# Feed-forward entry: PE gate/up matmuls for the first row tile waited half by half and interleaved with the second tile's transposes, and the second row tile's RMS norm reordered on VectorE in both layers

A Trainium2 kernel in raw Bass, reviewed for correctness before it was run.

## The reference

~~~python
import jax, jax.numpy as jnp
from jax import lax
import numpy as np
D_MODEL = 1024
BATCH = 1
SEQ = 256
DEPTH = 2
N_A_LAYERS = DEPTH // 2
N_B_LAYERS = DEPTH - N_A_LAYERS
RMS_EPS = 1e-6
RWKV_HEAD = 64
RWKV_HEADS = D_MODEL // RWKV_HEAD
LORA_DECAY = 64
LORA_AAA = 64
LORA_MV = 32
LORA_GATE = 160
LNX_EPS = 64e-5
ATT_HEAD = 64
HEADS_PER_GROUP = D_MODEL // ATT_HEAD
DILATED_GROUPS = ((128, 1), (512, 4), (2048, 16))
N_GROUPS = len(DILATED_GROUPS)
BLOCK = 128
ROPE_THETA = 10000.0
Q_WIDTH = N_GROUPS * HEADS_PER_GROUP * ATT_HEAD
O_WIDTH = HEADS_PER_GROUP * ATT_HEAD
D_FF = -(-8 * D_MODEL // (3 * 256)) * 256
kernel_name = "yoco_rwkv7_dilated_window_hybrid"
def rms_norm(x, g):
    x32 = x.astype(jnp.float32)
    y = x32 * lax.rsqrt(jnp.mean(x32 * x32, axis=-1, keepdims=True) + RMS_EPS)
    return (y * g.astype(jnp.float32)).astype(x.dtype)
def rope_tables(seq):
    inv = ROPE_THETA ** (-jnp.arange(0, ATT_HEAD, 2, dtype=jnp.float32) / ATT_HEAD)
    ang = jnp.arange(seq, dtype=jnp.float32)[:, None] * inv[None, :]
    return jnp.cos(ang), jnp.sin(ang)
def apply_rope(t, cos, sin):
    c = cos[None, :, None, None, :]
    s = sin[None, :, None, None, :]
    t32 = t.astype(jnp.float32)
    t1, t2 = jnp.split(t32, 2, axis=-1)
    return jnp.concatenate([t1 * c - t2 * s, t2 * c + t1 * s], axis=-1).astype(t.dtype)
def swiglu_ffn(x, norm_g, w_gu, w_down):
    h = rms_norm(x, norm_g)
    gate, up = jnp.split(h @ w_gu, 2, axis=-1)
    return (jax.nn.silu(gate) * up) @ w_down
def wkv7_scan(r, w, k, v, a, b):
    Bn, Sn, Hn, Nn = r.shape
    def step(state, inp):
        r_t, w_t, k_t, v_t, a_t, b_t = inp
        sa = jnp.einsum('bhij,bhj->bhi', state, a_t)
        state = (state * w_t[:, :, None, :] + sa[..., None] * b_t[:, :, None, :]
                 + v_t[..., None] * k_t[:, :, None, :])
        return state, jnp.einsum('bhij,bhj->bhi', state, r_t)
    xs = tuple(jnp.moveaxis(t, 1, 0) for t in (r, w, k, v, a, b))
    state0 = jnp.zeros((Bn, Hn, Nn, Nn), jnp.float32)
    _, out = lax.scan(step, state0, xs)
    return jnp.moveaxis(out, 0, 1)
def rwkv7_time_mix(x, v_first, norm_g, mu, w_r, w_k, w_v, w0, w1, w2, a0, a1, a2,
                   g1, g2, k_k, k_a, r_k, lnx_g, lnx_b, w_o, v_mix):
    Bn, Sn, Dn = x.shape
    f32 = jnp.float32
    h = rms_norm(x, norm_g)
    dx = jnp.pad(h, ((0, 0), (1, 0), (0, 0)))[:, :-1] - h
    xr, xw, xk, xv, xa, xg = (h + dx * mu[i] for i in range(6))
    r = xr @ w_r
    w = -jax.nn.softplus(-(w0 + jnp.tanh(xw @ w1) @ w2)) - 0.5
    k = xk @ w_k
    v = xv @ w_v
    if v_mix is None:
        v_first = v
    else:
        v0, v1, v2 = v_mix
        v = v + (v_first - v) * jax.nn.sigmoid(v0 + (xv @ v1) @ v2)
    a = jax.nn.sigmoid(a0 + (xa @ a1) @ a2)
    g = jax.nn.sigmoid(xg @ g1) @ g2
    heads = lambda t: t.astype(f32).reshape(Bn, Sn, RWKV_HEADS, RWKV_HEAD)
    kk = heads(k * k_k)
    kk = kk / jnp.maximum(jnp.sqrt(jnp.sum(kk * kk, axis=-1, keepdims=True)), 1e-12)
    k = k * (1.0 + (a - 1.0) * k_a)
    rh, kh, vh, ah = heads(r), heads(k), heads(v), heads(a)
    decay = jnp.exp(-jnp.exp(heads(w)))
    o = wkv7_scan(rh, decay, kh, vh, -kk, kk * ah)
    mean = jnp.mean(o, axis=-1, keepdims=True)
    var = jnp.mean(jnp.square(o - mean), axis=-1, keepdims=True)
    o = (o - mean) * lax.rsqrt(var + LNX_EPS)
    o = o.reshape(Bn, Sn, Dn) * lnx_g.astype(f32) + lnx_b.astype(f32)
    bonus = jnp.sum(rh * kh * r_k.astype(f32), axis=-1, keepdims=True) * vh
    y = (o + bonus.reshape(Bn, Sn, Dn)) * g.astype(f32)
    return y.astype(x.dtype) @ w_o, v_first
def dilated_window_attention(q, k, v, window, dilation):
    Bn, Sn, Hn, Dh = q.shape
    span = window // dilation
    L = Sn // dilation
    nblk = -(-L // BLOCK)
    Lp = nblk * BLOCK
    def to_blocks(t):
        t = t.reshape(Bn, L, dilation, Hn, Dh).transpose(0, 2, 1, 3, 4)
        t = jnp.pad(t, ((0, 0), (0, 0), (0, Lp - L), (0, 0), (0, 0)))
        return t.reshape(Bn, dilation, nblk, BLOCK, Hn, Dh)
    def with_prev(t):
        prev = jnp.pad(t, ((0, 0), (0, 0), (1, 0), (0, 0), (0, 0), (0, 0)))[:, :, :-1]
        return jnp.concatenate([prev, t], axis=3)
    qb = to_blocks(q)
    kc = with_prev(to_blocks(k))
    vc = with_prev(to_blocks(v))
    s = jnp.einsum('brnqhd,brnkhd->brnhqk', qb, kc,
                   preferred_element_type=jnp.float32) * (Dh ** -0.5)
    qi = jnp.arange(BLOCK)[:, None]
    kj = jnp.arange(2 * BLOCK)[None, :]
    dist = qi + BLOCK - kj
    nb = jnp.arange(nblk)[:, None, None]
    valid = (dist >= 0) & (dist <= span) & ((nb > 0) | (kj >= BLOCK))
    s = jnp.where(valid[None, None, :, None, :, :], s, -jnp.inf)
    m = jnp.max(s, axis=-1, keepdims=True)
    p = jnp.exp(s - m)
    den = jnp.sum(p, axis=-1, keepdims=True)
    o = jnp.einsum('brnhqk,brnkhd->brnqhd', p, vc.astype(jnp.float32))
    o = o / jnp.swapaxes(den, 3, 4)
    lse = jnp.swapaxes((m + jnp.log(den))[..., 0], 3, 4)
    o = o.reshape(Bn, dilation, Lp, Hn, Dh)[:, :, :L].transpose(0, 2, 1, 3, 4).reshape(Bn, Sn, Hn, Dh)
    lse = lse.reshape(Bn, dilation, Lp, Hn)[:, :, :L].transpose(0, 2, 1, 3).reshape(Bn, Sn, Hn)
    return o, lse
def shared_kv(x, kv_norm_g, w_kv, k_norm_g, cos, sin):
    Bn, Sn, _ = x.shape
    h = rms_norm(x, kv_norm_g)
    kv = (h @ w_kv).reshape(Bn, Sn, 2, N_GROUPS, HEADS_PER_GROUP, ATT_HEAD)
    k = apply_rope(rms_norm(kv[:, :, 0], k_norm_g[:, None, :]), cos, sin)
    return k, kv[:, :, 1]
def dilated_mixer(x, k_sh, v_sh, cos, sin, norm_g, w_q, q_norm_g, w_o):
    Bn, Sn, _ = x.shape
    h = rms_norm(x, norm_g)
    q = (h @ w_q).reshape(Bn, Sn, N_GROUPS, HEADS_PER_GROUP, ATT_HEAD)
    q = apply_rope(rms_norm(q, q_norm_g[:, None, :]), cos, sin)
    outs, lses = [], []
    for gi, (window, dilation) in enumerate(DILATED_GROUPS):
        o, l = dilated_window_attention(q[:, :, gi], k_sh[:, :, gi], v_sh[:, :, gi], window, dilation)
        outs.append(o)
        lses.append(l)
    alpha = jax.nn.softmax(jnp.stack(lses), axis=0)
    o = jnp.einsum('gbsh,gbshd->bshd', alpha, jnp.stack(outs))
    return o.reshape(Bn, Sn, O_WIDTH).astype(x.dtype) @ w_o
def setup_inputs(seed: int = 0) -> dict:
    key = jax.random.key(seed)
    ks = iter(jax.random.split(key, 64))
    D, NA, NB = D_MODEL, N_A_LAYERS, N_B_LAYERS
    nrm = lambda shape, scale: jax.random.normal(next(ks), shape, jnp.float32) * scale
    gain = lambda shape: 1.0 + nrm(shape, 0.02)
    return {
        "x": nrm((BATCH, SEQ, D), 1.0),
        "a_norm_g": gain((NA, D)),
        "a_mu": jax.random.uniform(next(ks), (NA, 6, D), jnp.float32),
        "a_w_r": nrm((NA, D, D), D ** -0.5),
        "a_w_k": nrm((NA, D, D), D ** -0.5),
        "a_w_v": nrm((NA, D, D), D ** -0.5),
        "a_w0": jax.random.uniform(next(ks), (NA, D), jnp.float32, -6.5, -1.5),
        "a_w1": nrm((NA, D, LORA_DECAY), D ** -0.5),
        "a_w2": nrm((NA, LORA_DECAY, D), 0.1 * LORA_DECAY ** -0.5),
        "a_a0": nrm((NA, D), 0.1),
        "a_a1": nrm((NA, D, LORA_AAA), D ** -0.5),
        "a_a2": nrm((NA, LORA_AAA, D), 0.5 * LORA_AAA ** -0.5),
        "a_v0": nrm((NA - 1, D), 0.1),
        "a_v1": nrm((NA - 1, D, LORA_MV), D ** -0.5),
        "a_v2": nrm((NA - 1, LORA_MV, D), 0.5 * LORA_MV ** -0.5),
        "a_g1": nrm((NA, D, LORA_GATE), D ** -0.5),
        "a_g2": nrm((NA, LORA_GATE, D), LORA_GATE ** -0.5),
        "a_k_k": 0.85 + nrm((NA, D), 0.05),
        "a_k_a": 1.0 + nrm((NA, D), 0.05),
        "a_r_k": -0.04 + nrm((NA, RWKV_HEADS, RWKV_HEAD), 0.02),
        "a_lnx_g": gain((NA, D)),
        "a_lnx_b": nrm((NA, D), 0.01),
        "a_w_o": nrm((NA, D, D), D ** -0.5),
        "kv_norm_g": gain((D,)),
        "w_kv": nrm((D, 2 * Q_WIDTH), D ** -0.5),
        "k_norm_g": gain((N_GROUPS, ATT_HEAD)),
        "b_norm_g": gain((NB, D)),
        "b_w_q": nrm((NB, D, Q_WIDTH), D ** -0.5),
        "b_q_norm_g": gain((NB, N_GROUPS, ATT_HEAD)),
        "b_w_o": nrm((NB, O_WIDTH, D), O_WIDTH ** -0.5),
        "f_norm_g": gain((DEPTH, D)),
        "f_w_gu": nrm((DEPTH, D, 2 * D_FF), D ** -0.5),
        "f_w_down": nrm((DEPTH, D_FF, D), D_FF ** -0.5),
    }
def reference(x, a_norm_g, a_mu, a_w_r, a_w_k, a_w_v, a_w0, a_w1, a_w2, a_a0, a_a1, a_a2,
              a_v0, a_v1, a_v2, a_g1, a_g2, a_k_k, a_k_a, a_r_k, a_lnx_g, a_lnx_b, a_w_o,
              kv_norm_g, w_kv, k_norm_g, b_norm_g, b_w_q, b_q_norm_g, b_w_o,
              f_norm_g, f_w_gu, f_w_down):
    cos, sin = rope_tables(x.shape[1])
    v_first = None
    k_sh = v_sh = None
    for layer in range(DEPTH):
        if layer < N_A_LAYERS:
            i = layer
            v_mix = None if i == 0 else (a_v0[i - 1], a_v1[i - 1], a_v2[i - 1])
            y, v_first = rwkv7_time_mix(
                x, v_first, a_norm_g[i], a_mu[i], a_w_r[i], a_w_k[i], a_w_v[i],
                a_w0[i], a_w1[i], a_w2[i], a_a0[i], a_a1[i], a_a2[i], a_g1[i], a_g2[i],
                a_k_k[i], a_k_a[i], a_r_k[i], a_lnx_g[i], a_lnx_b[i], a_w_o[i], v_mix)
            x = x + y
        else:
            j = layer - N_A_LAYERS
            x = x + dilated_mixer(x, k_sh, v_sh, cos, sin, b_norm_g[j], b_w_q[j],
                                  b_q_norm_g[j], b_w_o[j])
        x = x + swiglu_ffn(x, f_norm_g[layer], f_w_gu[layer], f_w_down[layer])
        if layer == N_A_LAYERS - 1:
            k_sh, v_sh = shared_kv(x, kv_norm_g, w_kv, k_norm_g, cos, sin)
    return x
_drawn_inputs = setup_inputs
def setup_inputs(seed=0):
    import zlib
    import numpy as np
    out = dict(_drawn_inputs(seed))
    spreads = {}
    factors = {'a_w1': 8.0,
     'a_w2': 8.0,
     'a_lnx_g': 5.291,
     'a_lnx_b': 8.0,
     'kv_norm_g': 8.0,
     'k_norm_g': 8.0,
     'b_norm_g': 8.0,
     'b_q_norm_g': 8.0,
     'f_norm_g': 2.877}
    for name, (base, spread) in spreads.items():
        noise = np.random.default_rng([zlib.crc32(name.encode()), seed]).standard_normal(out[name].shape)
        drawn = base * np.exp(spread * noise) if base else spread * noise
        out[name] = __import__('jax').numpy.asarray(drawn.astype(out[name].dtype))
    for name, factor in factors.items():
        out[name] = (out[name] * factor).astype(out[name].dtype)
    return out
~~~

## The kernel before

This version passed the check below.

Parts that the change does not touch are left out, as marked.

~~~python
import math
import numpy as np
import concourse.bass as bass
from concourse import mybir
from contextlib import ExitStack
F32 = mybir.dt.float32
I32 = mybir.dt.int32
F32R = mybir.dt.float32r
ALU = mybir.AluOpType
ACT = mybir.ActivationFunctionType
AX = mybir.AxisListType
P = 128
D, T = 1024, 256
KT, RT = D // P, T // P
HD = 64
LW, LG = 64, 160
FF = -(-8 * D // (3 * 256)) * 256
NF = FF // P
GROUPS = ((128, 1), (512, 4), (2048, 16))
NG = len(GROUPS)
KAPPA = math.exp(-0.5)
RMS_EPS, LNX_EPS = 1e-6, 64e-5
LEVELS = 7
QB = 32
NEG = -1e30
SCALE = HD ** -0.5
ROWS = ["mu0", "mu1", "mu2", "mu3", "mu4", "mu5", "w0", "a0", "k_k", "k_a", "r_k", "lnx_g", "lnx_b", "norm_g"]
NR = len(ROWS)
# ... lines 29 to 63 left out
CONSTS = constants()
CAT = {}
# ... lines 66 to 69 left out
NCONST = _at
def program(nc, ins, out):
    ctx = ExitStack()
    with ctx:
        def sb(name, shape, dt=F32):
            return ctx.enter_context(nc.sbuf_tensor(name, shape, dt))
        def sem(name):
            return ctx.enter_context(nc.semaphore(name))
# ... lines 78 to 80 left out
        gain = raws.enter_context(nc.sbuf_tensor("gain", [P, 2, D], F32))
        raws.close()
        vw_hi_ = raws.enter_context(nc.sbuf_tensor("vw_hi", [P, KT * 256], F32R))
        raws.close()
        sb("gain0", [P, D])
        wo_g = ctx.enter_context(nc.sbuf_tensor("wo_g", [P, D], F32R))
# ... lines 87 to 92 left out
        xv_hi_ = ctx.enter_context(nc.sbuf_tensor("xv_hi", [P, KT * T], F32R))
        ring = raws.enter_context(nc.sbuf_tensor("ring", [P, 6144], F32))
        raws.close()
        x_hi = raws.enter_context(nc.sbuf_tensor("x_hi", [P, 3, KT * 256], F32R))
        raws.close()
        sb("ring_head", [P, 5120])
        wo_r = ctx.enter_context(nc.sbuf_tensor("wo_r", [P, 1024], F32R))
        wmix = raws.enter_context(nc.sbuf_tensor("wmix", [P, 4, KT * 256], F32))
        raws.close()
        wmix_low = sb("wmix_low", [P, KT, D], F32R)
        WORK = 24588
# ... lines 104 to 108 left out
        raws.enter_context(nc.sbuf_tensor("under_x_lo", [P, 2 * KT * T], F32))
        x_lo = raws.enter_context(nc.sbuf_tensor("x_lo", [P, 3, KT * T], F32R))
        raws.close()
        first = ExitStack()
        work = first.enter_context(nc.sbuf_tensor("work", [P, WORK], F32))
        w_hi = first.enter_context(nc.sbuf_tensor("w_hi", [P, 2, KT * 256], F32R))
        y_hi, y_lo = (first.enter_context(nc.sbuf_tensor(n, [P, 2, T], F32R)) for n in ("y_hi", "y_lo"))
# ... lines 116 to 127 left out
        bank = [ctx.enter_context(nc.psum_tensor(f"bank{i}", [P, 512], F32)) for i in range(3)]
        wide = ctx.enter_context(nc.psum_tensor("wide", [P, 1024], F32))
        bank += [wide[:, 0:512], wide[:, 512:1024]]
        wide2 = ctx.enter_context(nc.psum_tensor("wide2", [P, 1024], F32))
        bank += [wide2[:, 0:512], wide2[:, 512:1024]]
        bank += [ctx.enter_context(nc.psum_tensor("bank7", [P, 512], F32))]
# ... lines 134 to 142 left out
        M = work[:, 0:8 * 512].rearrange("p (u m t) -> p u m t", u=8, m=4)
# ... lines 144 to 196 left out
        BLK = (slice(0, HD), slice(HD, P))
        QUARTERS = [slice(b * QB, (b + 1) * QB) for b in range(P // QB)]
        PAIRS = ((QUARTERS[0], QUARTERS[1]), (QUARTERS[2], QUARTERS[3]))
        corners = [v.rearrange("p (u t) -> p u t", u=4) for v in (flat_k, kkr.rearrange("p n t -> p (n t)"))]
        NGRP = D // 256
# ... lines 202 to 207 left out
        HALVES = (slice(0, KT * T // 2), slice(KT * T // 2, KT * T))
        WO_BANKS, WO_LAST = (0, 1, 7, 5), (0, 1, 5, 7)
        EARLY = 2
        MB, MK = (3, 4), (2, 5)
        first.close()
        second = ExitStack()
        def sb2(name, shape, dt=F32):
            return second.enter_context(nc.sbuf_tensor(name, shape, dt))
# ... lines 216 to 222 left out
        PASSES = ((0, 0), (0, 1), (1, 0))
        side = rows[:, 0:512].rearrange("p (m t) -> p m t", m=2)
        gsum, usum = rows[:, 512:768], rows[:, 768:1024]
        def gu_bank(b, m):
            return bank[4 + 2 * b + m]
        gus = [wsp[:, 1 - b, :, 0:2048].rearrange("p s (k m n) -> p s k m n", k=KT, m=2) for b in range(2)]
# ... lines 229 to 235 left out
        hkq = ctx.enter_context(nc.sbuf_tensor("hkq", [P, 2, 2, KT * T], F32R))
# ... lines 237 to 243 left out
        wo_h = ctx.enter_context(nc.sbuf_tensor("wo_h", [P, 512], F32R))
        sb("to_hsp", [P, 2 * 2 * 3072 - used - 512])
        oT = ctx.enter_context(nc.sbuf_tensor("oT", [P, KT, T], F32R))
        oT_lo = ctx.enter_context(nc.sbuf_tensor("oT_lo", [P, KT, T], F32R))
# ... lines 248 to 254 left out
        qkg_ = gains.enter_context(nc.sbuf_tensor("qkg", [P, 2, NG, HD], F32))
        qkg = qkg_[:, :, :, :]
        gains.close()
        HALF = KT // 2 * NG * P
        UNITS, RAWS = 6, 3
        EARLY_PIECES = {2: 0, 3: 1, 4: 2, 5: 3}
        wpj = ctx.enter_context(nc.sbuf_tensor("wpj", [P, 2, 2, HALF], F32R))
        NS = T + P
        pr, pT = ([v[:, :, 0:NS] for v in pair] for pair in ((pr0, pr1), (pT0, pT1)))
        OUT_BANKS = (0, 1, 3, 2)
        KEY_BANKS, QUERY_BANKS = (6, 2, 7, 3), (4, 5, 6, 7)
        SUMS, JOIN_TURNS = ((0, 0), (0, 1), (1, 0), (1, 1)), ((0, 0), (1, 0), (0, 1), (1, 1))
        root_of = [small[:, 16 + r:17 + r] for r in range(RT)]
        SCORES = [[bank[b][:, 0:NS] for b in pair] for pair in ((2, 7), (3, 5))]
        OUT = (bank[4][:, 0:P], bank[6][:, 0:P])
        RES = 2 * RT
# ... lines 271 to 276 left out
        QK = ((bank[2], bank[7]), (bank[3], bank[5]))
        rawh = [ring[:, i * HALF:(i + 1) * HALF] for i in range(RAWS)]
        asm = gsm
        MS, MV, RS = ([asm[:, a:a + 6] for a in at] for at in ((16, 40), (24, 52), (32, 58)))
# ... lines 281 to 283 left out
        wo_e = ctx.enter_context(nc.sbuf_tensor("wo_e", [P, 512], F32R))
        slot0, slot1 = (wpj[:, h, :, :].rearrange("p s n -> p (s n)") for h in range(2))
        WO_PIECES = ((0, 0, wo_g[:, :]), (0, 2, wo_r[:, :]), (0, 4, wo_h[:, :]), (0, 5, wo_e[:, :]), (0, 6, hkq[:, 1, 0, 1024:2048]),
# ... lines 287 to 306 left out
        def _(sp):
            for r in range(RT):
                sp.dma_start(x[:, r, :], ins["x"][0][r * P:(r + 1) * P, :]).then_inc(s_x[r], 16)
            def load_gain(i, src):
                sp.dma_start(gain[:, i, :], src.partition_broadcast(P)).then_inc(s_gain[i], 16)
            sp.dma_start(ident, ins["const"][:, 0:P]).then_inc(s_ident_rows, 16)
            sp.dma_start(rows[0:NR, :], ins["rows"]).then_inc(s_ident_rows, 16)
# ... lines 314 to 322 left out
            def load_columns(i, it):
                sp.dma_start(wmix[:, i, :].rearrange("p (k n) -> p k n", k=KT),
                             cols[i][:, :, bass.ds(it * 256, 256)]).then_inc(s_wm[i], 16)
            def load_out(it):
                sp.dma_start(wmix[:, 3, :].rearrange("p (n d) -> p n d", n=2), wo_rows[it]).then_inc(s_wm[3], 16)
# ... lines 328 to 346 left out
            def load_ffn(layer, f, b, n, first):
                gu = ins["f_w_gu"][layer].rearrange("(k p) (m n) -> p m k n", p=P, m=2)
                if not first:
                    sp.wait_ge(S("dve_gu_lo"), n)
                for m in range(2):
                    sp.dma_start(raw[b][:, 0:2048].rearrange("p (k m n) -> p k m n", k=KT, m=2)[:, :, m, :],
# ... lines 353 to 370 left out
            ffn(0)
            sp.wait_ge(S("dve_hn"), 2 * RT)
            load_gain(0, ins["kv_norm_g"])
            load_gain(1, ins["b_norm_g"][0])
# ... lines 375 to 377 left out
            def load_half(p, u, fresh):
# ... lines 379 to 382 left out
                for g in range(NG):
                    sp.dma_start(rawh[u % RAWS].rearrange("p (k g n) -> p k g n", g=NG, n=P)[:, :, g, :],
                                 srcs[u // 2][:, k0:k0 + KT // 2, g, bass.ds(c0, P)]).then_inc(s_raw[u % RAWS], 16)
            sp.wait_ge(S("dve_gu_lo"), NF - 1)
            load_half(0, 0, True)
            sp.wait_ge(S("dve_dn_lo"), NF - 1)
            load_half(0, 1, True)
            sp.wait_ge(S("dve_gu_lo"), NF)
            sp.wait_ge(S("dve_dn_lo"), NF)
            load_half(0, 2, True)
# ... lines 393 to 413 left out
        def _(pe):
# ... lines 415 to 419 left out
            def turn_rows(src, n0, tiles=range(RT)):
                for r in tiles:
                    pe.wait_ge(S(src[1]), n0 + r + 1)
                    for j in range(2):
# ... lines 424 to 426 left out
                        m.then_inc(S("pe_turned"), 1)
            def turn_half_rows(n0, r):
                for j in range(2):
                    pe.wait_ge(S("dve_hn"), n0 + 2 * r + j + 1)
                    for q in range(4):
                        k = 4 * j + q
# ... lines 433 to 496 left out
            def turn_output(it, chunks=range(2), b=2):
# ... lines 498 to 501 left out
                m.then_inc(S("pe_on"), 1)
            def product_o(it, tiles=range(RT), done=0, halves_=range(2)):
                if it < NGRP:
                    pe.wait_ge(S("dve_mix_lo"), it * 6)
# ... lines 506 to 724 left out
                        u = 2 * n + h
                        hh = slice(h * HD, (h + 1) * HD)
                        o = hcols(bank[6], u)
                        mm(o, M[:, 4 + u, 3, :], Vn[:, 1, n, hh], False, False)
                        m = mm(o, M[:, 4 + u, 1, :], UUs[:, 1, n, hh], False, h == 1)
                m.then_inc(S("pe_o"), 1)
            pe.wait_ge(s_wm[1], 16)
            pe.wait_ge(S("dve_xk"), 1)
            project(7, 1, xk, "pe_k", [0])
            pe.wait_ge(S("act_lora"), 4)
            second_rank(0)
            join_gate()
            pe.wait_ge(S("dve_xk"), 2)
            project(7, 1, xk, "pe_k", (1, 2, 3))
            pe.wait_ge(s_const, 16)
            group(0, behind=False)
            for it in range(1, NGRP):
                group(it, ahead=it < NGRP - 1)
            product_o(NGRP, [0])
            keep_clock(1, 4)
            turn_output(NGRP, [1], 3)
            keep_clock(6, 4)
            product_o(NGRP, [1], 1, [0])
            turn_half_rows(0, 0)
            product_o(NGRP, [1], 1, [1])
            def ffn(layer):
                base = layer * NF
                def high_rows(f, b, r):
                    cut = slice(r * P, (r + 1) * P)
                    pe.wait_ge(S("dve_hsp"), 4 * layer + 2 * r + 2)
                    pe.wait_ge(S("act_gu_hi"), f + (base + 1))
                    for m_ in range(2):
                        o = gu_bank(b, m_).rearrange("p (s t) -> p s t", s=2)[:, :, cut]
                        for k in range(KT):
                            mm(o, gus[b][:, 0, k, m_, :], hparts[:, :, k, cut], r == 0 and k == 0, False)
                def low_weights(b, m_, cut=slice(0, T)):
                    for k in range(KT):
                        m = mm(gu_bank(b, m_)[:, cut], gus[b][:, 1, k, m_, :], hparts[:, 0, k, cut], False, k == KT - 1 and cut.stop == T)
                    if cut.stop == T:
                        m.then_inc(S("pe_gu"), 1)
                def gate_up(f, b):
                    pe.wait_ge(S("act_gu_hi"), f + (base + 1))
                    pe.wait_ge(S("dve_us"), f + (base - 1))
                    for m_ in range(2):
                        for k in range(KT):
                            mm(gu_bank(b, m_), gus[b][:, 0, k, m_, :], hparts[:, :, k, :], k == 0, False)
                    pe.wait_ge(S("dve_gu_lo"), f + (base + 1))
                    for m_ in range(2):
                        low_weights(b, m_)
                def down(f, b, first=False, last=False):
                    pe.wait_ge(S("dve_act"), f + (base + 1))
                    pe.wait_ge(S("dve_dn_lo"), f + (base + 1))
                    for r, j in JOIN_TURNS if last and layer == 0 else SUMS:
                        for n, (sa_, sw) in enumerate(PASSES):
                            m = mm(bank[2 * r + j], asp[:, b, sa_, r * P:(r + 1) * P],
                                   dns[b][:, sw, j * 512:(j + 1) * 512], first and n == 0, last and n == 2)
                        if last:
                            m.then_inc(S("pe_sums"), 1)
                    if not last:
                        m.then_inc(S("pe_dn"), 1)
                high_rows(0, 0, 0)
                if layer == 0:
                    pe.wait_ge(S("dve_xadd"), 4 * NGRP)
                high_rows(1, 1, 0)
                if layer == 0:
                    turn_half_rows(0, 1)
                else:
                    turn_half_rows(2 * RT, 1)
                    pe.wait_ge(S("dve_gu_lo"), base + 1)
                    for m_ in range(2):
                        low_weights(0, m_, slice(0, P))
                for f in range(2):
                    high_rows(f, f, 1)
                    pe.wait_ge(S("dve_gu_lo"), f + (base + 1))
                    for m_ in range(2):
                        low_weights(f, m_, slice(P if layer > 0 and f == 0 else 0, T))
                down(0, 0, first=True)
                gate_up(2, 0)
                down(1, 1)
                with pe.Fori(1, NF // 2 - 1) as i:
                    gate_up(2 * i + 1, 1)
                    down(2 * i, 0)
                    gate_up(2 * i + 2, 0)
                    down(2 * i + 1, 1)
                f = NF - 2
                gate_up(f + 1, 1)
                down(f, 0)
                down(f + 1, 1, last=True)
            ffn(0)
            def turn_keys(i):
                r, j = JOIN_TURNS[i]
                pe.wait_ge(S("dve_ahn"), i + 1)
                for q in range(4):
                    k = 4 * j + q
                    m = pe.transpose(bank[KEY_BANKS[2 * r + j]][:, q * P:(q + 1) * P], ahn[:, r, k * P:(k + 1) * P], ident)
                m.then_inc(S("pe_turned"), 1)
            def turn_roots():
                pe.wait_ge(S("pool_rs"), 3 * RT)
                pe.wait_ge(S("dve_aturned"), 4)
                pick = ident.rearrange("p (t c) -> p c t", c=RES)
                for r in range(RT):
                    for e in range(2):
                        for row in range(RT):
                            at = e * HD + row * (HD // RT)
                            m = mm(bank[2][at:at + HD // RT, r:r + 1], pick[:, 2 * r + e, :], small[:, 4 + row:5 + row])
                m.then_inc(S("pe_lora"), 1)
            turn_keys(0)
# ... lines 832 to 841 left out
            def product_out(r, j, ks):
                for k in ks:
                    piece, high = wo_at(j, k)
                    pe.wait_ge(S("dve_wo_lo"), piece + 1)
                    o, cut = bank[OUT_BANKS[2 * r + j]], slice(r * P, (r + 1) * P)
                    mm(o, oT[:, k, cut], high, k == 0, False)
                    mm(o, oT_lo[:, k, cut], high, False, False)
                    m = mm(o, oT[:, k, cut], wmix_low[:, k, j * 512:(j + 1) * 512], False, k == KT - 1)
                if KT - 1 in ks:
                    m.then_inc(S("pe_awo"), 1)
            def heads(p, b):
# ... lines 853 to 922 left out
                A, B = p is not None, b is not None
# ... lines 924 to 962 left out
        def _(act):
            def A(o, i, f, **k):
                return act.activation(o, i, f, **k)
            def squares(n, scratch, rows_ready=None, count=0, tiles=range(RT)):
                for r in tiles:
                    if n == 0:
                        act.wait_ge(s_x[r], 16)
                    if rows_ready:
                        act.wait_ge(S(rows_ready), count + 2 * (r + 1))
                    if n or r:
                        act.wait_ge(S("act_ss"), n * RT + r)
                    A(scratch, x[:, r, :], ACT.Square, accum_out=small[:, r:r + 1]).then_inc(S("act_ss"), 1)
            def half_squares(stage, r, halves_=range(2)):
                for j in halves_:
                    i = 2 * r + j
# ... lines 978 to 988 left out
                    o = ahn2[:, 0, cols] if stage == 1 else squared[:, cols]
                    A(o, x[:, r, cols], ACT.Square, scale=D ** -0.5, accum_out=small[:, 8 + i:9 + i]).then_inc(S("act_hs"), 1)
            squares(0, scratch0, tiles=[0])
            act.wait_ge(s_x[1], 16)
            act.wait_ge(S("act_ss"), 1)
            A(scratch0[:, 0:512], x[:, 1, 0:512], ACT.Square, scale=D ** -0.5, accum_out=small[:, 1:2]).then_inc(S("act_ss"), 1)
            act.wait_ge(S("pool_rs"), 2)
            A(hn[:, 1, 512:D], x[:, 1, 512:D], ACT.Copy, scale=small[:, 5:6]).then_inc(S("act_hn0"), 1)
            act.wait_ge(S("dve_par"), 1)
            for r in range(RT):
# ... lines 999 to 1022 left out
            def group(it, behind=True, ahead=True):
# ... lines 1024 to 1086 left out
                if not ahead:
                    act.dma_start(gain[:, 1, :], ins["f_norm_g"][0].partition_broadcast(P)).then_inc(s_gain[1], 16)
                A(vT, bank[6], ACT.Copy).then_inc(S("act_v"), 1)
                act.wait_ge(S("pe_tk"), it + 1)
# ... lines 1091 to 1147 left out
            def ffn(layer):
# ... lines 1149 to 1157 left out
                def sides(f, b, used=True):
                    for m_ in range(2):
                        act.wait_ge(S("pe_gu"), f * 2 + (2 * base + m_ + 1))
                        if used:
                            act.wait_ge(S("dve_us" if m_ else "dve_gs"), f + base)
                        A(side[:, m_, :], gu_bank(b, m_)[:, T:2 * T], ACT.Copy).then_inc(S("act_side"), 1)
                def silu(f, b):
                    act.wait_ge(S("dve_gs"), f + (base + 1))
# ... lines 1166 to 1234 left out
            act.wait_ge(S("pe_lora"), 4)
            A(small[:, 16:16 + RT], bank[2][:, 0:RT], ACT.Copy).then_inc(S("act_lora"), 1)
            act.wait_ge(S("act_lora"), 6)
            copy_raw(0, 0, 0)
            def heads(p, b, follow=True):
# ... lines 1240 to 1257 left out
                def copy_v(r):
                    act.wait_ge(S("pe_half"), p * (2 * UNITS) + (r + 11))
                    lo, up = BLK
                    def scaled(dst, cols, src, from_):
                        return A(Vs[r][dst, cols].rearrange("p (b n) -> p b n", n=P), src, ACT.Copy, scale=root_of[r][from_, :])
                    def of(part, groups):
                        return bank[r][part, 0:384].rearrange("p (b n) -> p b n", n=P)[:, groups, :]
# ... lines 1265 to 1276 left out
                X, B = p is not None, b is not None
# ... lines 1278 to 1308 left out
        def _(dve):
# ... lines 1310 to 1314 left out
            class Seq:
# ... lines 1316 to 1319 left out
                def start(self, it, per):
                    self.it, self.per, self.k = it, per, 0
                def mark(self, m):
                    m.then_inc(chain, 1)
                    if self.it is None:
                        self.n += 1
                    else:
                        self.k += 1
                def sync(self):
                    if self.it is None:
                        dve.wait_ge(chain, self.n)
                    else:
                        dve.wait_ge(chain, self.it * self.per + (self.n + self.k))
                def end(self, count):
                    assert self.k == self.per, (self.k, self.per)
                    self.n += count * self.per
                    self.it = None
            q = Seq()
            def step(m):
                q.mark(m)
                q.sync()
            dve.memset(onec[:, :], 1.0).then_inc(S("dve_ones"), 1)
            dve.wait_ge(S("dve_ones"), 1)
            dve.memset(mhalf[:, :], -0.5).then_inc(S("dve_mhalf"), 1)
            for hp in (slice(LG - P, HD), slice(HD, P)):
                q.mark(dve.memset(g2s[hp, 1, :], 0.0))
            def scale_rows(o, gi, count, r, name):
                dve.wait_ge(s_gain[gi], count)
                stt(o[:, r, :], x[:, r, :], small[:, 4 + r:5 + r], gain[:, gi, :], ALU.mult, ALU.mult).then_inc(S(name), 1)
            def mean_row(stage, r):
                dve.wait_ge(S("act_hs"), 4 * stage + (r + 3 if stage == 1 else 2 * r + 2))
                dve.tensor_scalar(small[:, 2 + r:3 + r], small[:, 8 + 2 * r:9 + 2 * r], small[:, 9 + 2 * r:10 + 2 * r], RMS_EPS,
                                  ALU.add, ALU.add).then_inc(S("dve_ms"), 1)
            def scale_half(stage, r, j, o, gi, count, name):
                dve.wait_ge(s_gain[gi], count)
                dve.wait_ge(S("pool_rs"), (stage + 1) * RT + r + 1)
                cols = slice(j * 512, (j + 1) * 512)
                stt(o[:, r, cols], x[:, r, cols], small[:, 4 + r:5 + r], gain[:, gi, cols], ALU.mult, ALU.mult).then_inc(S(name), 1)
            def half_norm(layer, r, gi, count):
                mean_row(2 * layer, r)
                for j in range(2):
                    scale_half(2 * layer, r, j, fhn, gi, count, "dve_hn")
            dve.wait_ge(S("act_ss"), 1)
            dve.tensor_scalar(small[:, 2:3], small[:, 0:1], 1.0 / D, RMS_EPS, ALU.mult, ALU.add).then_inc(S("dve_ms"), 1)
            dve.wait_ge(s_x[1], 16)
            step(dve.tensor_tensor_reduce(hn[:, 1, 512:D], x[:, 1, 512:D], x[:, 1, 512:D], 1.0 / D, 0.0, ALU.mult, ALU.add, small[:, 8:9]))
            dve.wait_ge(S("act_ss"), 2)
            dve.tensor_scalar(small[:, 3:4], small[:, 1:2], small[:, 8:9], RMS_EPS, ALU.add, ALU.add).then_inc(S("dve_ms"), 1)
            dve.wait_ge(S("pool_rs"), 1)
            dve.tensor_scalar(hn[:, 0, :], x[:, 0, :], small[:, 4:5], None, ALU.mult).then_inc(S("dve_hn0"), 1)
            dve.wait_ge(S("pe_par"), 1)
            dve.tensor_copy(par[:, :, :], bank[7][:, 0:KT * NR].rearrange("p (k n) -> p k n", k=KT)).then_inc(S("dve_par"), 1)
            dve.wait_ge(S("pool_rs"), 2)
            dve.tensor_scalar(hn[:, 1, 0:512], x[:, 1, 0:512], small[:, 5:6], None, ALU.mult).then_inc(S("dve_hn0"), 1)
            dve.wait_ge(S("dve_par"), 1)
            ka = ROWS.index("k_a")
            def group_columns(it):
                two = bass.ds(it * 2, 2)
                q.mark(dve.tensor_copy(pg[:, :, 0:NR], par[:, two, :]))
                q.sync()
                dve.tensor_copy(pg[:, :, NR:NR + 1].rearrange("p n o -> p (n o)"), omk[:, two]).then_inc(S("dve_pg"), 1)
            for r in range(RT):
# ... lines 1382 to 1418 left out
            def gu_lo(f, b, base):
                dve.wait_ge(S("act_gu_hi"), f + (base + 1))
                low_part(wsp[:, 1 - b, 1, 0:2048], raw[b][:, 0:2048], wsp[:, 1 - b, 0, 0:2048], "dve_gu_lo")
            def norm_output(it, c, meanwhile=None, squaring=None):
                o = bank[(3, 6)[c]][:, 0:T].rearrange("p (u i) -> p u i", u=4)
                cut = slice(c * T, (c + 1) * T)
                st = [gsm[:, 8 * i + 4 * c:8 * i + 4 * c + 4] for i in range(6)]
                dve.wait_ge(S("pe_o"), it * 2 + (c - 1))
                step(dve.tensor_reduce(st[1], o, AX.X, ALU.add))
                step(dve.tensor_scalar(st[2], st[1], 1.0 / HD, None, ALU.mult))
                wide_ = [st[i].rearrange("p (u o) -> p u o", o=1).broadcast_to([P, 4, HD]) for i in (2, 5)]
                occ = oc[:, cut].rearrange("p (u i) -> p u i", u=4)
                tt(occ, o, wide_[0], ALU.subtract).then_inc(S("dve_oc"), 1)
                if squaring:
                    squaring()
                dve.wait_ge(S("act_osq"), it * 2 + (c - 1))
                step(dve.tensor_reduce(st[3], osq[:, cut].rearrange("p (u i) -> p u i", u=4), AX.X, ALU.add))
                dve.tensor_scalar(st[4], st[3], 1.0 / HD, LNX_EPS, ALU.mult, ALU.add).then_inc(S("dve_var"), 1)
                if meanwhile:
# ... lines 1438 to 1440 left out
            def gate_turned(it):
                dve.wait_ge(S("pe_on"), it)
                for n in range(2):
                    cut = slice(n * T, (n + 1) * T)
                    m = stt(yT[:, n, :], bank[2][:, cut], pl[:, n, 0:1], gT[:, cut], ALU.mult, ALU.mult)
                q.mark(m)
            def gate_output(it, c=None):
                cut = slice(0, T) if c is None else slice(c * P, (c + 1) * P)
                b = 3 if c == 1 else 2
                dve.wait_ge(S("pe_on"), it + (c or 0))
                y, bo, ga = yT[:, :, cut], *(v.rearrange("p (n t) -> p n t", n=2)[:, :, cut] for v in (bv, gT))
                for n in range(2):
                    m = stt(y[:, n, :], bank[b].rearrange("p (n t) -> p n t", n=2)[:, n, cut], pl[:, n, 0:1], ga[:, n, :], ALU.mult, ALU.mult)
                step(m)
                tt(y, y, bo, ALU.add).then_inc(S("dve_y"), 1)
# ... lines 1456 to 1460 left out
            def group(it, behind=True, ahead=True):
                two = bass.ds(it * 2, 2)
                def scans():
                    dve.wait_ge(S("act_sz"), it + 1)
                    for n in range(2):
                        for c in range(2):
                            m = dve.tensor_tensor_scan(Gs[:, 2 * n + c, 1:129], onec[:, :], sz[:, n, c * P:(c + 1) * P], 0.0, ALU.mult, ALU.add)
                    q.mark(m)
                def low_half(kind, h):
                    dst, raw_, hi = {"xk": (x_lo[:, 1, :], xk.rearrange("p k t -> p (k t)"), x_hi[:, 1, :]),
                                     "xr": (x_lo[:, 0, :], xr.rearrange("p k t -> p (k t)"), x_hi[:, 0, :]),
                                     "kw": (mix_lo[:, 1, :], wmix[:, 1, :], kw_hi), "rw": (mix_lo[:, 0, :], wmix[:, 0, :], rw_hi),
                                     "ow": (mix_lo[:, 3, :], wmix[:, 3, :], ow_hi)}[kind]
                    cut = HALVES[h]
                    low_part(dst[:, cut], raw_[:, cut], hi[:, cut], "dve_x_lo" if kind[0] == "x" else "dve_mix_lo")
                def low_values():
                    if not behind:
# ... lines 1478 to 1557 left out
                if not behind:
                    receptances()
                q.sync()
                tt(flat(bP), bb, En, ALU.mult).then_inc(S("dve_scaled"), 1)
                if not behind:
                    q.mark(dve.tensor_copy(pl[:, :, :], par[:, two, lg:lg + 2]))
                    low_half("xk", 1)
                if behind:
                    q.sync()
                    tt(yT.rearrange("p n t -> p (n t)"), yT.rearrange("p n t -> p (n t)"), bv, ALU.add).then_inc(S("dve_y"), 1)
                    q.mark(dve.tensor_copy(pl[:, :, :], par[:, two, lg:lg + 2]))
                    dve.wait_ge(S("act_y_hi"), it)
                    low_part(y_lo[:, :, :], yT[:, :, :], y_hi[:, :, :], "dve_y_lo")
# ... lines 1571 to 1593 left out
                for l in range(1, LEVELS - 1):
# ... lines 1595 to 1619 left out
                    if l == 3:
                        dve.wait_ge(S("pe_bonus"), it + 1)
                        dve.wait_ge(S("act_v"), it + 1)
                        q.mark(tt(bv, bank[7], vT, ALU.mult))
                dve.wait_ge(S("act_g"), it + 1)
                q.sync()
                for n in range(2):
                    cut = slice(n * T, (n + 1) * T)
                    m = stt(bv[:, cut], bv[:, cut], pl[:, n, 1:2], gT[:, cut], ALU.add, ALU.mult)
                q.mark(m)
                if ahead:
                    low_key_weights(1)
# ... lines 1632 to 1656 left out
                dve.wait_ge(S("act_w_hi"), p * UNITS + (u + 1))
                low_part(wpj[:, u % 2, 1, :], rawh[u % RAWS], wpj[:, u % 2, 0, :], "dve_w_lo")
            gate_output(NGRP, 0)
            norm_output(NGRP, 1, lambda: add_output(NGRP, [0]))
            add_output(NGRP, [1])
            gate_output(NGRP, 1)
            def add_out(i):
                dve.wait_ge(S("pe_awo"), i + 1)
                xv_ = x[:, i // 2, (i % 2) * 512:(i % 2 + 1) * 512]
                tt(xv_, bank[OUT_BANKS[i]], xv_, ALU.add).then_inc(S("dve_awo"), 1)
            def add_sum(layer, n):
                r, j = (JOIN_TURNS, SUMS)[layer][n]
                dve.wait_ge(S("pe_sums"), 4 * layer + n + 1)
                xv_ = x[:, r, j * 512:(j + 1) * 512]
                tt(xv_, bank[2 * r + j], xv_, ALU.add).then_inc(S("dve_ffn"), 1)
            def ffn(layer):
                base = layer * NF
                def rows_lo(r):
                    for j in range(2):
                        dve.wait_ge(S("act_hsp"), 4 * layer + 2 * r + j + 1)
                        part = [hparts[:, s_, 4 * j:4 * j + 4, r * P:(r + 1) * P] for s_ in range(2)]
                        low_part(part[1], bank[2 * r + j].rearrange("p (q t) -> p q t", q=4), part[0], "dve_hsp")
                if layer == 0:
                    half_norm(0, 0, 1, 16)
                    add_output(NGRP, [2])
                    rows_lo(0)
                    add_output(NGRP, [3])
                    half_norm(0, 1, 1, 16)
                    rows_lo(1)
                    gu_lo(1, 1, base)
                    dn_lo(0, 0, base)
                else:
                    add_out(0)
                    add_out(1)
                    half_norm(1, 0, 0, 32)
                    add_out(2)
                    rows_lo(0)
                    gu_lo(0, 0, base)
                    gu_lo(1, 1, base)
                    dn_lo(0, 0, base)
                    add_out(3)
                    half_norm(1, 1, 0, 32)
                    rows_lo(1)
                def product(f, b, later=True):
                    for m_, (total, done) in enumerate(((gsum, "dve_gs"), (usum, "dve_us"))):
                        dve.wait_ge(S("act_side"), f * 2 + (2 * base + m_ + 1))
                        if later:
                            dve.wait_ge(S("act_sg" if m_ == 0 else "dve_act"), f + base)
                        tt(total, gu_bank(b, m_)[:, 0:T], side[:, m_, :], ALU.add).then_inc(S(done), 1)
                    dve.wait_ge(S("act_sg"), f + (base + 1))
                    dve.wait_ge(S("dve_us"), f + (base + 1))
                    step(tt(am[:, :], sg[:, b, :], usum, ALU.mult))
                    step(dve.tensor_copy(asp[:, b, 0, :], am[:, :]))
                    low_part(asp[:, b, 1, :], am[:, :], asp[:, b, 0, :], "dve_act")
                def tile(f, b, more=True, later=True):
                    product(f, b, later)
                    if more:
                        gu_lo(f + 2, b, base)
                    dn_lo(f + 1, 1 - b, base)
                q.start(None, 0)
                tile(0, 0, later=layer > 0)
                tile(1, 1)
                with dve.Fori(1, NF // 2 - 1) as i:
                    q.start(i - 1, 4)
                    tile(2 * i, 0)
                    tile(2 * i + 1, 1)
                q.end(NF // 2 - 2)
                tile(NF - 2, 0, more=False)
                if layer == 0:
                    half_lo(0, 0)
# ... lines 1727 to 1730 left out
            ffn(0)
            def rows_lo(parts, banks, n0, tiles):
                for i in tiles:
                    dve.wait_ge(S("act_aturned"), n0 + i + 1)
# ... lines 1735 to 1737 left out
            def gain_half(n):
                r, j = JOIN_TURNS[n]
                cols = slice(j * 512, (j + 1) * 512)
                dve.wait_ge(S("dve_ffn"), n + 1)
                tt(ahn[:, r, cols], x[:, r, cols], gain[:, 0, cols], ALU.mult).then_inc(S("dve_ahn"), 1)
            def gain_row(r):
                tt(ahn2[:, r, :], x[:, r, :], gain[:, 1, :], ALU.mult).then_inc(S("dve_ahn"), 1)
            dve.wait_ge(s_gain[0], 16)
            dve.wait_ge(s_gain[1], 32)
            add_sum(0, 0)
            gain_half(0)
            add_sum(0, 1)
            gain_half(1)
            rows_lo(kparts, KEY_BANKS, 0, (0, 1))
            add_sum(0, 2)
            gain_half(2)
            add_sum(0, 3)
            gain_half(3)
            rows_lo(kparts, KEY_BANKS, 0, [2])
            dve.wait_ge(S("act_hs"), 8)
            gain_row(0)
            rows_lo(kparts, KEY_BANKS, 0, [3])
            gain_row(1)
            mean_row(1, 0)
            mean_row(1, 1)
            half_lo(0, 1)
            rows_lo(qparts, QUERY_BANKS, 4, range(4))
            half_lo(0, 2)
            def heads(p, b, follow=True):
# ... lines 1767 to 1772 left out
                def norm_rotate(w, r):
# ... lines 1774 to 1781 left out
                    cosb = rot[:, w, 0, r, :, :].rearrange("p g (o d) -> p g o d", o=1).broadcast_to([P, NG, 2, HD])
                    q.mark(tt(am1[:, :, :, :], akn[:, :, :, :], cosb, ALU.mult))
                    for c, d in ((0, 32), (32, 0)):
                        sinb = rot[:, w, 1, r, :, c:c + 32].rearrange("p g (o d) -> p g o d", o=1).broadcast_to([P, NG, 2, 32])
# ... lines 1786 to 1810 left out
                X, B = p is not None, b is not None
# ... lines 1812 to 1839 left out
        def _(pool):
# ... lines 1841 to 1843 left out
            def norm_root(n):
                for r in range(RT):
                    pool.wait_ge(S("dve_ms"), n * RT + r + 1)
                    root(small[:, 4 + r:5 + r], small[:, 2 + r:3 + r], 1).then_inc(S("pool_rs"), 1)
            norm_root(0)
            pool.wait_ge(S("dve_mix"), 2)
# ... lines 1850 to 1884 left out
ROW_INPUTS = ["a_mu", "a_w0", "a_a0", "a_k_k", "a_k_a", "a_r_k", "a_lnx_g", "a_lnx_b", "a_norm_g"]
INS = ["x", "a_w_r", "a_w_k", "a_w_v", "a_w1", "a_w2", "a_a1", "a_a2", "a_g1", "a_g2", "a_w_o", "kv_norm_g", "w_kv", "k_norm_g",
       "b_norm_g", "b_w_q", "b_q_norm_g", "b_w_o", "f_norm_g", "f_w_gu", "f_w_down"]
def kernel(**inputs):
# ... lines 1889 to 1894 left out
    for name in INS + ["const", "rows"]:
# ... lines 1896 to 1899 left out
        args[name] = nc.dram_tensor(f"in_{name}", a.shape, mybir.dt.from_np(a.dtype), kind="ExternalInput").ap()
    out = nc.dram_tensor("out", (1, T, D), F32, kind="ExternalOutput").ap()
# ... lines 1902 to 1905 left out
~~~

## The change

The change shortens the stretch between the last residual add and the first feed-forward products. On TensorE, `high_rows` starts on the first four contraction tiles as soon as their half of the normalised rows is split. The transposes of the second row tile move between the two sides of the second gate/up tile, in the same way for both layers. On VectorE, `gained_norm` multiplies x by the gain while the squares and the root are still being computed, so only one per-row scaling is left after the root arrives. In layer 1 the low part of the first down weights is put off until after the second row tile's split.

~~~diff
--- before.py
+++ after.py
@@ -748,21 +748,21 @@
             turn_half_rows(0, 0)
             product_o(NGRP, [1], 1, [1])
             def ffn(layer):
                 base = layer * NF
-                def high_rows(f, b, r):
+                def high_rows(f, b, r, sides_=range(2)):
                     cut = slice(r * P, (r + 1) * P)
-                    pe.wait_ge(S("dve_hsp"), 4 * layer + 2 * r + 2)
                     pe.wait_ge(S("act_gu_hi"), f + (base + 1))
-                    for m_ in range(2):
-                        o = gu_bank(b, m_).rearrange("p (s t) -> p s t", s=2)[:, :, cut]
-                        for k in range(KT):
-                            mm(o, gus[b][:, 0, k, m_, :], hparts[:, :, k, cut], r == 0 and k == 0, False)
-                def low_weights(b, m_, cut=slice(0, T)):
+                    for j in range(2):
+                        pe.wait_ge(S("dve_hsp"), 4 * layer + 2 * r + j + 1)
+                        for m_ in sides_:
+                            o = gu_bank(b, m_).rearrange("p (s t) -> p s t", s=2)[:, :, cut]
+                            for k in range(4 * j, 4 * j + 4):
+                                mm(o, gus[b][:, 0, k, m_, :], hparts[:, :, k, cut], r == 0 and k == 0, False)
+                def low_weights(b, m_):
                     for k in range(KT):
-                        m = mm(gu_bank(b, m_)[:, cut], gus[b][:, 1, k, m_, :], hparts[:, 0, k, cut], False, k == KT - 1 and cut.stop == T)
-                    if cut.stop == T:
-                        m.then_inc(S("pe_gu"), 1)
+                        m = mm(gu_bank(b, m_)[:, 0:T], gus[b][:, 1, k, m_, :], hparts[:, 0, k, :], False, k == KT - 1)
+                    m.then_inc(S("pe_gu"), 1)
                 def gate_up(f, b):
                     pe.wait_ge(S("act_gu_hi"), f + (base + 1))
                     pe.wait_ge(S("dve_us"), f + (base - 1))
                     for m_ in range(2):
@@ -784,21 +784,16 @@
                         m.then_inc(S("pe_dn"), 1)
                 high_rows(0, 0, 0)
                 if layer == 0:
                     pe.wait_ge(S("dve_xadd"), 4 * NGRP)
-                high_rows(1, 1, 0)
-                if layer == 0:
-                    turn_half_rows(0, 1)
-                else:
-                    turn_half_rows(2 * RT, 1)
-                    pe.wait_ge(S("dve_gu_lo"), base + 1)
-                    for m_ in range(2):
-                        low_weights(0, m_, slice(0, P))
+                high_rows(1, 1, 0, [0])
+                turn_half_rows(2 * RT * layer, 1)
+                high_rows(1, 1, 0, [1])
                 for f in range(2):
                     high_rows(f, f, 1)
                     pe.wait_ge(S("dve_gu_lo"), f + (base + 1))
                     for m_ in range(2):
-                        low_weights(f, m_, slice(P if layer > 0 and f == 0 else 0, T))
+                        low_weights(f, m_)
                 down(0, 0, first=True)
                 gate_up(2, 0)
                 down(1, 1)
                 with pe.Fori(1, NF // 2 - 1) as i:
@@ -1349,8 +1344,18 @@
             def mean_row(stage, r):
                 dve.wait_ge(S("act_hs"), 4 * stage + (r + 3 if stage == 1 else 2 * r + 2))
                 dve.tensor_scalar(small[:, 2 + r:3 + r], small[:, 8 + 2 * r:9 + 2 * r], small[:, 9 + 2 * r:10 + 2 * r], RMS_EPS,
                                   ALU.add, ALU.add).then_inc(S("dve_ms"), 1)
+            def gained_norm(layer, r, gi, count):
+                halves_ = [slice(j * 512, (j + 1) * 512) for j in range(2)]
+                dve.wait_ge(s_gain[gi], count)
+                q.mark(tt(fhn[:, r, halves_[0]], x[:, r, halves_[0]], gain[:, gi, halves_[0]], ALU.mult))
+                mean_row(2 * layer, r)
+                q.mark(tt(fhn[:, r, halves_[1]], x[:, r, halves_[1]], gain[:, gi, halves_[1]], ALU.mult))
+                q.sync()
+                dve.wait_ge(S("pool_rs"), (2 * layer + 1) * RT + r + 1)
+                for cols in halves_:
+                    dve.tensor_scalar(fhn[:, r, cols], fhn[:, r, cols], small[:, 4 + r:5 + r], None, ALU.mult).then_inc(S("dve_hn"), 1)
             def scale_half(stage, r, j, o, gi, count, name):
                 dve.wait_ge(s_gain[gi], count)
                 dve.wait_ge(S("pool_rs"), (stage + 1) * RT + r + 1)
                 cols = slice(j * 512, (j + 1) * 512)
@@ -1680,9 +1685,9 @@
                     half_norm(0, 0, 1, 16)
                     add_output(NGRP, [2])
                     rows_lo(0)
                     add_output(NGRP, [3])
-                    half_norm(0, 1, 1, 16)
+                    gained_norm(0, 1, 1, 16)
                     rows_lo(1)
                     gu_lo(1, 1, base)
                     dn_lo(0, 0, base)
                 else:
@@ -1692,12 +1697,12 @@
                     add_out(2)
                     rows_lo(0)
                     gu_lo(0, 0, base)
                     gu_lo(1, 1, base)
+                    add_out(3)
+                    gained_norm(1, 1, 0, 32)
+                    rows_lo(1)
                     dn_lo(0, 0, base)
-                    add_out(3)
-                    half_norm(1, 1, 0, 32)
-                    rows_lo(1)
                 def product(f, b, later=True):
                     for m_, (total, done) in enumerate(((gsum, "dve_gs"), (usum, "dve_us"))):
                         dve.wait_ge(S("act_side"), f * 2 + (2 * base + m_ + 1))
                         if later:
~~~

## The check

The check is the build for the chip, then a run in the instruction-level simulator with its race detector on. The run must end, and the outputs must be finite and agree with the reference within bounds. The ways it can end:

A. it passes
B. a data race: two accesses to the same memory (SBUF, PSUM or DRAM) that nothing orders, a PSUM bank conflict among them
C. a semaphore race: a wait that different increments can meet, or an increment or clear that is not ordered with a wait and can change what the wait sees
D. deadlock or hang: instructions wait on each other for ever, whether the build finds the cycle, the simulator stops, or the run times out
E. NaN or inf turns up in an output or on the way
F. wrong values: finite, but they differ from the reference by more than the check allows
G. a read of memory that was never written or still holds another tile's data, or an access out of bounds
H. the build refuses the kernel: no space, an operand or instruction that the hardware rules do not allow, or a check of the builder such as low-precision accumulation
I. the chip stops the program with an error

## The review, before the run

**x read early in `gained_norm` (least trusted).** The old `scale_half` read x only after `mean_row` had waited on `act_hs` and then on `pool_rs`. Those waits ordered it after VectorE's own residual add.

The new first product, `q.mark(tt(fhn[:, r, halves_[0]], x[:, r, halves_[0]], ...))`, comes before `mean_row`. It reads x[:, 1, 0:512], which `add_output(NGRP, [2])` (layer 0) or `add_out(2)` (layer 1) wrote on the same engine. The Trainium skill's VectorE page says program order alone does not make a same-engine read-after-write safe. This kernel waits explicitly elsewhere, for example on `dve_ffn` in `gain_half`.

No `dve_xadd` or `dve_awo` wait is added here. Besides the gain wait, which concerns only the gain, the VectorE waits in between are `act_hsp` in `rows_lo(0)`, the PE wait of the last add and, in layer 1, `act_gu_hi`. The order is carried only if ScalarE squares half (1,0) before it signals one of those. `half_squares` takes `halves_`, so ScalarE could square that half ahead of the first split. Stage 1 also needs the parameter, so it proves nothing, and the ScalarE call order is not shown. This stays open.

The second half is safe. It follows `mean_row`, which waits for `act_hs` 4 (layer 0) or 12 (layer 1), and both squares come after both adds.

**fhn[:, 1].** It is now written before the squares finish. This is safe unless the ScalarE scratch `squared` shares those bytes. The name suggests a separate buffer, but its definition is not shown. The PE products have finished by then, because the last add waits for them. The in-place scaling follows `q.sync()`, which covers both marked products. PE reads fhn only after `dve_hn`.

**Counts.**
- `dve_hn`: still two per row tile. `turn_half_rows(2 * RT * layer, 1)` waits for 3, 4 in layer 0 and 7, 8 in layer 1, as before.
- `pool_rs`: `(2 * layer + 1) * RT + r + 1` gives 4 and 8, equal to the old expression.
- `dve_hsp`: `4 * layer + 2 * r + j + 1` matches one increment per half in `rows_lo`. Contraction tiles 4j to 4j+3 are exactly that half.
- `pe_gu`: one per tile and side, as before.
- `chain`: `gained_norm` runs outside the Fori, so `q.n` grows by two. The per-trip count of 4 is untouched.

**PSUM.**
- The start flag `r == 0 and k == 0` fires once per gate/up bank, in j = 0. Row tile 1 uses other columns, whose bits are clear, so its first write overwrites. Interleaving the two sides touches separate banks.
- The row-1 transposes go to banks 2 and 3, after `dve_hn`, hence after their earlier readers.
- Bank 5 holds output chunk 2 in layer 0 and is now rewritten after `dve_hsp` 1 instead of 2. The VectorE read of bank 5 precedes `rows_lo(0)` j = 0 in the queue, so the same in-order completion protects it. Bank 7 keeps the `dve_xadd` wait.

**Gain reload.** SP reloads gain after `dve_hn` 4. Both gain reads finish before the `q.sync()` that precedes those increments.

**Deadlock.** In layer 1 `dn_lo(0, 0, base)` moves after `rows_lo(1)`. PE needs it only in `down(0, 0)`, and layer 0 already used this order. `add_out(3)` needs only products issued before `ffn(1)`. `high_rows(1, 1, 0, [0])` needs `act_gu_hi` before the transposes, as before.

**Low weights.** Layer 1 no longer splits columns at P. One pass covers 0:T after both row tiles are ready.

**Numerics and build.** x·g·rs replaces x·rs·g in fp32, a rounding difference. Operand forms match existing calls.

The open item is a real hazard if ScalarE squares half (1,0) after the first split. The rest closes, and the placement (half 0 early, half 1 after `mean_row`) looks like an author tracking that order.

Chances: A 53, B 38, C 1, D 3, E 1, F 2, G 1, H 1, I 0.

Forecast: A

## The result

The version failed with a data race.

~~~text
RaceCondition: Single-core race (core 0)
READ(x) without proper synchronization with prior op WRITE(x) which is DVE instruction #468, but this READ is only synchronized with DVE instructions through #467.
Prior Instruction I-7423 : DVE TensorTensor wait:S[pe_wo]>=15 out=[dt.float32@x_set+1024:[[2048, 128], [1, 512]]] in=[dt.float32@wide2_set:[[1024, 128], [1, 512]], dt.float32@x_set+1024:[[2048, 128], [1, 512]]] op=AluOpType.add  update:S[dve_xadd]++1
Current Instruction I-7431 : DVE TensorTensor wait:S[gain1_loaded]>=16 out=[dt.float32@fhn_set+1024:[[2048, 128], [1, 512]]] in=[dt.float32@x_set+1024:[[2048, 128], [1, 512]], dt.float32@gain_set+1024:[[2048, 128], [1, 512]]] op=AluOpType.mult  update:S[dve_step]++1
~~~

## The repair

A later version passed the same check. Against the failing version:

~~~diff
--- before.py
+++ after.py
@@ -1341,21 +1341,24 @@
             def scale_rows(o, gi, count, r, name):
                 dve.wait_ge(s_gain[gi], count)
                 stt(o[:, r, :], x[:, r, :], small[:, 4 + r:5 + r], gain[:, gi, :], ALU.mult, ALU.mult).then_inc(S(name), 1)
             def mean_row(stage, r):
                 dve.wait_ge(S("act_hs"), 4 * stage + (r + 3 if stage == 1 else 2 * r + 2))
                 dve.tensor_scalar(small[:, 2 + r:3 + r], small[:, 8 + 2 * r:9 + 2 * r], small[:, 9 + 2 * r:10 + 2 * r], RMS_EPS,
                                   ALU.add, ALU.add).then_inc(S("dve_ms"), 1)
             def gained_norm(layer, r, gi, count):
                 halves_ = [slice(j * 512, (j + 1) * 512) for j in range(2)]
+                done, n = ("dve_xadd", 4 * NGRP - 4) if layer == 0 else ("dve_awo", 0)
                 dve.wait_ge(s_gain[gi], count)
+                dve.wait_ge(S(done), n + 2 * r + 1)
                 q.mark(tt(fhn[:, r, halves_[0]], x[:, r, halves_[0]], gain[:, gi, halves_[0]], ALU.mult))
                 mean_row(2 * layer, r)
+                dve.wait_ge(S(done), n + 2 * r + 2)
                 q.mark(tt(fhn[:, r, halves_[1]], x[:, r, halves_[1]], gain[:, gi, halves_[1]], ALU.mult))
                 q.sync()
                 dve.wait_ge(S("pool_rs"), (2 * layer + 1) * RT + r + 1)
                 for cols in halves_:
                     dve.tensor_scalar(fhn[:, r, cols], fhn[:, r, cols], small[:, 4 + r:5 + r], None, ALU.mult).then_inc(S("dve_hn"), 1)
             def scale_half(stage, r, j, o, gi, count, name):
                 dve.wait_ge(s_gain[gi], count)
                 dve.wait_ge(S("pool_rs"), (stage + 1) * RT + r + 1)
                 cols = slice(j * 512, (j + 1) * 512)
~~~

## Why

The fault is the position of the first line of work in `gained_norm`: `q.mark(tt(fhn[:, r, halves_[0]], x[:, r, halves_[0]], gain[:, gi, halves_[0]], ALU.mult))`. It reads x with no wait tied to the write of that half. Its only wait of its own is `dve.wait_ge(s_gain[gi], count)`, which concerns the gain.

The tool's two instructions match this. A row of x is 2048 elements per partition, so `x_set+1024` with 512 columns is x[:, 1, 0:512]. The prior write takes its input from `wide2_set` at offset 0, which is bank 5, and updates `dve_xadd`. That is chunk 2 of the last output, `add_output(NGRP, [2])`. The current read waits for `gain1_loaded` at 16, writes `fhn_set+1024` and updates `dve_step`. That is the first product of `gained_norm(0, 1, 1, 16)`, in layer 0.

The VectorE order in layer 0 is:

1. `half_norm(0, 0, 1, 16)`, ending with the second `dve_hn` increment;
2. `add_output(NGRP, [2])`, the write;
3. `rows_lo(0)`, which waits for `act_hsp`;
4. `add_output(NGRP, [3])`;
5. the new read.

On the printed PE lines, everything that can come back to VectorE by then stops just before the write. `turn_half_rows(0, 0)` waits for `dve_hn` 1 and 2, and `product_o(NGRP, [1], 1, [1])` follows it. PE's own wait, `pe.wait_ge(S("dve_xadd"), 4 * NGRP)`, stands later, after `high_rows(0, 0, 0)`. The second `dve_hn` instruction is directly ahead of the add in the queue. This fits "only synchronized with DVE instructions through #467" against a write at #468.

The old `half_norm` called `mean_row` first. Its wait for `act_hs` 4, and then the `pool_rs` wait in `scale_half`, stood in front of every read of x. The change moved one read above both.

The repair selects `done, n`, then adds `dve.wait_ge(S(done), n + 2 * r + 1)` before the first product. NGRP is 4, so in layer 0 this is 12 + 2 + 1 = 15. The four last adds raise `dve_xadd` to 13, 14, 15 and 16, so 15 is chunk 2. In layer 1 it is `dve_awo` 3, which `add_out(2)` raises. This is a cure: the read now waits for the completion of its own producer. The increment is earlier in the same queue, so the wait cannot hang.

The second added wait, `n + 2 * r + 2`, guards the second half. That read already follows `mean_row`, whose `act_hs` count includes ScalarE's squares of both halves. The version before, which passed, had that count in front of its own reads of x, so this wait looks redundant. Removing it was not run. No other line changed.

The evidence does not settle two things. Layer 1 has the same shape, with `add_out(2)` before `gained_norm(1, 1, 0, 32)`, but the check stopped in layer 0. ScalarE's order of squares and splits is left out above; the message shows only that it does not carry this write back in time.

## On a chip

Harm on a chip looks unlikely but is not excluded. The Trainium skill's VectorE page measured stale same-engine reads without a semaphore, and found that one intervening VectorE instruction removed them; here the split of row tile 0 and another add lie between the write and the read. No run on a chip is shown, and that measurement is not a guarantee for these shapes.

## The review in hindsight

The review named the exact read, the exact write and the missing `dve_xadd` or `dve_awo` wait, then chose A. The step that went wrong was "the placement (half 0 early, half 1 after `mean_row`) looks like an author tracking that order". That let a guess about ScalarE's order, which is left out above, tip the forecast while the item stayed open.

The printed PE lines already weighed the other way. `turn_half_rows(0, 0)` waits, as far as it is printed, for `dve_hn` 1 and 2, and the second comes from the VectorE instruction directly before the add. `product_o(NGRP, [1], 1, [1])` follows with no printed `dve_xadd` wait, and the wait for 4 * NGRP comes after `high_rows(0, 0, 0)`. So, on the printed lines, neither a split signal nor the last product brings `dve_xadd` 15 back through PE. What remained was a route through ScalarE, such as a square done early, which no printed line states. `gain_half` waits for `dve_ffn` before it reads x, so the kernel's own convention also pointed to a missing wait.

The bank, count and deadlock checks raised nothing that the run contradicts.

## What to carry to other kernels

When a read is moved earlier in an engine's queue, list the waits it used to stand behind and find which one ordered it after its producer. If that wait is now below the read, the read needs another wait that covers the producer, such as one on the producer's own semaphore, or, when the producer is an earlier compute instruction of the same engine, such a wait or an explicit drain. Follow the signals that remain back to the last producer instruction they prove; stopping one instruction short of the write is enough for a race.
